# A change to a kernel

A Trainium2 kernel in Tile for eight cores. Each change is traced through the code before it is run; then its result is given, and at the end why.

## The inputs

From the reference program:

~~~python
D_MODEL = 4096
BATCH = 1
SEQ = 256
DEPTH = 1
MIX_WIDTH = D_MODEL
CONV_WIDTH = MIX_WIDTH // 2
ATTN_WIDTH = MIX_WIDTH - CONV_WIDTH
HEAD_DIM = 128
N_Q_HEADS = ATTN_WIDTH // HEAD_DIM
N_KV_HEADS = max(1, N_Q_HEADS // 4)
GQA_GROUP = N_Q_HEADS // N_KV_HEADS
KV_WIDTH = N_KV_HEADS * HEAD_DIM
WINDOW = 128
BLOCK = 128
DN_ALPHA = (2.0 * DEPTH) ** 0.25
DN_BETA = (8.0 * DEPTH) ** -0.25
LN_EPS = 1e-5
NEG_INF = -1e30
OFF_CB = 0
OFF_CC = OFF_CB + CONV_WIDTH
OFF_CH = OFF_CC + CONV_WIDTH
OFF_CZ = OFF_CH + CONV_WIDTH
OFF_Q = OFF_CZ + CONV_WIDTH
OFF_K = OFF_Q + ATTN_WIDTH
OFF_V = OFF_K + KV_WIDTH
OFF_AZ = OFF_V + KV_WIDTH
PROJ_WIDTH = OFF_AZ + ATTN_WIDTH
kernel_name = "hybrid_shortconv_swa_deepnorm_encoder"
_drawn_inputs = setup_float32
def setup_float32(seed: int = 0) -> dict:
    key = jax.random.key(0)
    ks = jax.random.split(key, 10)
    x = jax.random.normal(ks[0], (BATCH, SEQ, D_MODEL), jnp.float32)
    emb_ln_g = 1.0 + 0.02 * jax.random.normal(ks[1], (D_MODEL,), jnp.float32)
    emb_ln_b = 0.02 * jax.random.normal(ks[2], (D_MODEL,), jnp.float32)
    col_scale = (jnp.ones((PROJ_WIDTH,), jnp.float32)
                 .at[OFF_CH:OFF_CZ].set(DN_BETA)
                 .at[OFF_V:OFF_AZ].set(DN_BETA))
    w_in = (jax.random.normal(ks[3], (DEPTH, D_MODEL, PROJ_WIDTH), jnp.float32)
            * (D_MODEL ** -0.5) * col_scale)
    conv_w = jax.random.normal(ks[4], (DEPTH, 3, CONV_WIDTH), jnp.float32) * (3.0 ** -0.5)
    sink = 0.5 * jax.random.normal(ks[5], (DEPTH, N_Q_HEADS), jnp.float32)
    w_out = (jax.random.normal(ks[6], (DEPTH, MIX_WIDTH, D_MODEL), jnp.float32)
             * (MIX_WIDTH ** -0.5) * DN_BETA)
    ln_g = 1.0 + 0.02 * jax.random.normal(ks[7], (DEPTH, D_MODEL), jnp.float32)
    ln_b = 0.02 * jax.random.normal(ks[8], (DEPTH, D_MODEL), jnp.float32)
    return {"x": x, "emb_ln_g": emb_ln_g, "emb_ln_b": emb_ln_b, "w_in": w_in,
            "conv_w": conv_w, "sink": sink, "w_out": w_out, "ln_g": ln_g, "ln_b": ln_b}
def setup_float32(seed=0):
    import zlib
    import numpy as np
    out = dict(_drawn_inputs(seed))
    spreads = {}
    factors = {'emb_ln_g': 2.707, 'emb_ln_b': 2.752, 'sink': 64.0, 'ln_g': 7.968, 'ln_b': 7.991}
    for name, (base, spread) in spreads.items():
        noise = np.random.default_rng([zlib.crc32(name.encode()), seed]).standard_normal(out[name].shape)
        drawn = base * np.exp(spread * noise) if base else spread * noise
        out[name] = __import__('jax').numpy.asarray(drawn.astype(out[name].dtype))
    for name, factor in factors.items():
        out[name] = (out[name] * factor).astype(out[name].dtype)
    return out
def setup_inputs():
    return {k: jnp.asarray(v).astype(jnp.bfloat16) for k, v in setup_float32(0).items()}
~~~

## The kernel

This version passes the check below.

~~~python
import numpy as np
import concourse.bass as bass
import concourse.tile as tile
from concourse import masks, mybir
from concourse.libnrt import (
    PhysicalAddress,
    get_dma_mask_from_physical,
    logical_to_physical_core_id,
)
FP32 = mybir.dt.float32
BF16 = mybir.dt.bfloat16
ALU = mybir.AluOpType
ACTF = mybir.ActivationFunctionType
AX = mybir.AxisListType
D = 4096
KT = 32
OFF_CB, OFF_CC, OFF_CH, OFF_CZ = 0, 2048, 4096, 6144
OFF_Q, OFF_K, OFF_AZ = 8192, 10240, 11264
EPS = 1e-5
ALPHA = 2.0 ** 0.25
SCALE = 128 ** -0.5
GROUPS = [list(range(8))]
ALL = ("core_a", "core_b", "hbm")
def input_shard_spec():
    return {
        "sink": (None, ALL),
        "conv_w": (None, None, ALL),
        "ln_g": (None, ALL),
        "ln_b": (None, ALL),
        "w_out": (None, None, ALL),
    }
def kernel(tc, ins, outs):
    nc = tc.nc
    x, w_in, w_out = ins["x"], ins["w_in"], ins["w_out"]
    out = outs[0]
    slopes = np.exp2(-8.0 * np.arange(1, 17, dtype=np.float32) / 16).astype(np.float32)
    slope_t = nc.inline_tensor(slopes.reshape(8, 2), name="slopes_t")
    with tc.manual_schedule(), tc.sbuf_pool(name="big", bufs=1) as big, tc.sbuf_pool(
        name="wk", bufs=2
    ) as wk, tc.psum_pool(name="acc", bufs=6) as accp, tc.psum_pool(
        name="tp", bufs=2
    ) as tpp:
        xv = x[0].rearrange("(m p) c -> p m c", p=128)
        xc = big.tile([128, 2, 2, 512], BF16, name="xc", tag="xc")
        xs = big.tile([128, 2, 384], BF16, name="xs")
        def load_x(eng, c, a=0, b=512):
            eng.dma_start(out=xc[:, c, :, a:b], in_=xv[:, :, c * 512 + a : c * 512 + b])
        gbrow = big.tile([64, 128], BF16, name="gbrow")
        load_x(nc.sync, 0, 0, 256)
        load_x(nc.scalar, 0, 256, 512)
        load_x(nc.scalar, 1, 0, 256)
        load_x(nc.scalar, 1, 256, 512)
        nc.gpsimd.dma_start(out=gbrow[0:32, :], in_=ins["emb_ln_g"].rearrange("(k c) -> k c", k=32))
        nc.gpsimd.dma_start(out=gbrow[32:64, :], in_=ins["emb_ln_b"].rearrange("(k c) -> k c", k=32))
        warm = big.tile([128, 512], BF16, name="warm", tag="sb")
        nc.vector.memset(warm[:], 0.0)
        epst = big.tile([128, 1], FP32, name="epst")
        nc.vector.memset(epst[:], EPS)
        actw = big.tile([128, 1], FP32, name="actw")
        nc.scalar.activation(actw[:], epst[:], ACTF.Copy)
        ident = big.tile([128, 128], BF16, name="ident")
        masks.make_identity(nc, ident[:])
        hall = big.tile([128, KT, 258], BF16, name="hall")
        hc = hall[:, 0:8, :]
        hB = [hall[:, 8 + 8 * j : 16 + 8 * j, :] for j in range(3)]
        stx = big.tile([128, 8, 12], FP32, name="stx")
        kvr = big.tile([128, 258], FP32, name="kvr")
        kv2 = big.tile([128, 2, 256], BF16, name="kv2")
        coll_a = tc.collective(
            replica_groups=GROUPS, stream="kv", shared_outs=[*hB, stx[:], kvr[:], kv2[:]], sems=6
        )
        cc = coll_a.__enter__()
        def hT(l):
            return hall[:, l, :]
        def arms(engines=(mybir.EngineType.Pool,)):
            for arm in tc.SwitchCoreId(list(engines), n=128):
                base = arm.logical - arm.logical % 8
                phys = [logical_to_physical_core_id(base + i, arm.node_id_4) for i in range(8)]
                mask = [get_dma_mask_from_physical(p, phys[0]) for p in phys]
                yield arm, arm.logical % 8, phys, mask
        def gather(s, dst, src):
            inc = cc.remote_dma_broadcast_einops(dst, src, remote_sem=s, repeat="R p f -> S p R f")
            cc.wait_inc(s, inc, acquire=[dst])
        def gather_pair(s, pairs):
            inc = 0
            for dst, src in pairs:
                inc += cc.remote_dma_broadcast_einops(dst, src, remote_sem=s, repeat="R p f -> S p R f")
            cc.wait_inc(s, inc, acquire=[dst for dst, _ in pairs])
        def after(later, earlier, why):
            tc.add_manual_dep(
                later.ins,
                earlier.ins.name,
                mybir.DependencyInfo(mybir.DependencyClass.Sync, mybir.DependencyReason.DATA),
                reason=why,
            )
        pid = nc.partition_id()
        qcol = pid * 256
        half = (pid // 2) % 2
        kvcol = (pid % 2) * 512 + (pid // 4) * 256
        wv = w_in[0].rearrange("(kt p) c -> p kt c", p=128)
        wslab = w_in[0][1024:4096, :].rearrange("(r j p) c -> p j r c", r=8, j=3)
        def load_w(dst, off, n, k0, k1):
            if k0 < 8:
                src = wv[:, k0:k1, bass.ds(off, n)]
            else:
                j, r0 = divmod(k0 - 8, 8)
                src = wslab[:, j, r0 : r0 + k1 - k0, bass.ds(off, n)]
            return nc.sync.dma_start(out=dst[:, k0:k1, :], in_=src)
        wq = big.tile([128, KT, 256], BF16, name="wq", tag="wq")
        wkv = big.tile([128, 16, 256], BF16, name="wkv", tag="wkv")
        waz = big.tile([128, KT, 256], BF16, name="waz", tag="waz")
        wconv = [big.tile([128, KT, 256], BF16, name=f"wc{i}") for i in range(4)]
        sink_sb = big.tile([128, 2], BF16, name="sink_sb")
        slope_sb = big.tile([128, 2], FP32, name="slope_sb")
        for c in range(2):
            load_w(wq, OFF_Q + qcol, 256, 2 * c, 2 * c + 2)
            load_w(waz, OFF_AZ + qcol, 256, 2 * c, 2 * c + 2)
            if c == 0:
                nc.sync.dma_start(out=xs[:], in_=xv[:, :, bass.ds(pid * 384 + 1024, 384)])
            early = load_w(wconv[0], OFF_CC + qcol, 256, 2 * c, 2 * c + 2)
        landed = []
        def load_group(c):
            first = None
            for w, off in ((wq, OFF_Q), (waz, OFF_AZ), (wconv[0], OFF_CC)):
                step = 2 if (c, w) == (1, wconv[0]) or (c % 2 == 0 and w is wq) else 4
                for k in range(4 * c, 4 * c + 4, step):
                    if (c, k) == (1, 6):
                        break
                    d = load_w(w, off + qcol, 256, k, k + step)
                    first = first or d
                landed.append(d)
            return first
        load_group(1)
        woA = big.tile([128, 16, 512], BF16, name="woA", tag="wq")
        woC = big.tile([128, 16, 512], BF16, name="woC", tag="waz")
        wov = w_out[0].rearrange("(kt p) c -> p kt c", p=128)
        mhalf = big.tile([128, 2], FP32, name="mhalf")
        nc.vector.memset(mhalf[:], -0.5)
        psg = accp.tile([128, 1024], BF16, name="acc")
        pslab = accp.tile([128, 1024], BF16, name="acc")
        pt1 = accp.tile([128, 1024], BF16, name="acc")
        acc = [accp.tile([128, 512], FP32, name="acc") for _ in range(6)]
        acc[4], acc[5] = acc[5], acc[4]
        def warm_mm(n, c=512):
            for i in range(n):
                nc.tensor.matmul(acc[0][:, 0:c], warm[:, 0:128], warm[:, 0:c], start=True, stop=True)
        warm_mm(5)
        warm_mm(1, 256)
        gT = big.tile([128, KT], FP32, name="gT")
        cen = big.tile([128, 2], FP32, name="cen")
        stats = big.tile([128, 2, 10, 6], FP32, name="stats")
        spare = stats[:].rearrange("p m a f -> p m (a f)")
        for m in range(2):
            nc.vector.tensor_scalar(
                spare[:, m, 0:32], xc[:, 0, m, 0:32], 1.0 / 32, None, op0=ALU.mult, op1=ALU.add, accum_out=cen[:, m : m + 1]
            )
        def center(t, ms=range(2)):
            for m in ms:
                nc.vector.tensor_scalar(t[:, m, :], t[:, m, :], cen[:, m : m + 1], None, op0=ALU.subtract)
        def transp(h, between=None):
            c = h // 2
            kts = (2 * h, 2 * h + 1)
            if h == 1:
                ps = [pt1[:, k * 256 : 256 + k * 256] for k in range(2)]
            else:
                ps = [tpp.tile([128, 1024], BF16, name="tp")[:, 0:256] for k in range(2)]
            for k in range(2):
                o = (h % 2) * 256 + k * 128
                for m in range(2):
                    nc.tensor.transpose(ps[k][:, m * 128 : (m + 1) * 128], xc[:, c, m, o : o + 128], ident[:])
            if between is not None:
                between()
            for k, kt in enumerate(kts):
                if kt in (1, 7):
                    nc.vector.tensor_scalar(hc[:, kt, 0:256], ps[k], gT[:, kt : kt + 1], None, op0=ALU.mult)
                else:
                    nc.scalar.activation(hc[:, kt, 0:256], ps[k], ACTF.Copy, scale=gT[:, kt : kt + 1])
        wtiles = [w[:, :, j * 128 : (j + 1) * 128] for w in (wq, waz, wconv[0]) for j in range(2)]
        def mm1(tiles, k0, k1):
            for i in tiles:
                for k in range(k0, k1):
                    nc.tensor.matmul(
                        acc[i][:, 0:258], wtiles[i][:, k, :], hT(k), start=(k == 0), stop=(k == KT - 1)
                    )
        mv = big.tile([128, 2, 2], FP32, name="mv")
        srow = big.tile([128, 2, 2], FP32, name="srow")
        rstd = srow[:, 1, :]
        sb = big.tile([128, 2, 256], FP32, name="sb", tag="sb")
        gaz = big.tile([128, 2, 256], FP32, name="gaz")
        strow = big.tile([128, 512], FP32, name="strow", tag="xown")
        def stat_rows():
            nc.vector.tensor_copy(stats[:, :, 2:10, :], stx[:].rearrange("p r (m f) -> p m r f", m=2))
            for m in range(2):
                nc.vector.bn_aggr(mv[:, m, :], stats[:, m])
            veps = big.tile([128, 2], FP32, name="veps")
            nc.vector.tensor_scalar(veps[:], mv[:, :, 1], EPS, None, op0=ALU.add)
            nc.gpsimd.tensor_tensor(rstd, veps[:], mhalf[:], op=ALU.pow)
            nc.vector.tensor_scalar(srow[:, 0, :], mv[:, :, 0], -1.0, None, op0=ALU.mult)
            nc.gpsimd.dma_start(
                out=strow[0:1].rearrange("o (p c) -> o p c", c=4),
                in_=srow[:].rearrange("p a m -> p (a m)"),
            )
            nc.gpsimd.partition_broadcast(gaz[:].rearrange("p a t -> p (a t)"), strow[0:1])
            nc.scalar.activation(
                sb[:].rearrange("q a (m p) -> q a m p", m=2),
                gaz[:].rearrange("q j t -> q (j t)").rearrange("q (p a m) -> q a m p", a=2, m=2),
                ACTF.Copy,
            )
        gb_sb = big.tile([128, 2, KT], BF16, name="gb_sb")
        gTs = big.tile([128, 3], FP32, name="gTs")
        hS = big.tile([128, 3, 258], BF16, name="hS")
        stS = big.tile([128, 12], FP32, name="stS")
        oo = [[big.tile([128, 8, 256], BF16, name=f"o{m}{a}") for a in range(2)] for m in range(2)]
        uu = [big.tile([128, 258], FP32, name=f"uu{j}") for j in range(2)]
        for t in uu:
            nc.gpsimd.memset(t[:], 0.0)
        negd = big.tile([128, 512], FP32, name="negd", tag="negd")
        msk = big.tile([128, 512], FP32, name="msk", tag="msk")
        nc.gpsimd.iota(
            negd[:].rearrange("p (m k) -> p m k", m=2),
            pattern=[[128, 2], [-1, 256]],
            base=0,
            channel_multiplier=1,
            allow_small_or_imprecise_dtypes=True,
        )
        nc.gpsimd.tensor_scalar(msk[:], negd[:], 0.0, None, op0=ALU.min)
        gbS = big.tile([128, 3, 2], BF16, name="gbS")
        center(xc[:, 0, :, 0:256])
        center(xc[:, 0, :, 256:512])
        nc.tensor.transpose(psg[:, 0:32], gbrow[0:32, :], ident[0:32, 0:32])
        nc.scalar.activation(gT[:], psg[:, 0:32], ACTF.Copy)
        def spread_gb():
            nc.tensor.transpose(pslab[:, 0:64], gbrow[:], ident[0:64, 0:64])
            center(xc[:, 1, :, 0:256], (0,))
            gb = pslab[:, 0:64].rearrange("p (w k) -> p w k", w=2)
            nc.vector.tensor_copy(hc[:, :, 256:258], gb[:, :, 0:8].rearrange("p w k -> p k w"))
            nc.vector.tensor_copy(gb_sb[:], gb)
        transp(0, spread_gb)
        transp(1)
        center(xc[:, 1, :, 0:256], (1,))
        nc.vector.tensor_copy(gbS[:], gb_sb[:, :, bass.ds(pid * 3 + 8, 3)].rearrange("p w k -> p k w"))
        nc.vector.tensor_copy(gTs[:], gbS[:, :, 0])
        center(xc[:, 1, :, 256:512])
        center(xs[:])
        mm1((0, 1), 0, 2)
        transp(2)
        mm1((2, 3), 0, 2)
        for j in range(3):
            for m in range(2):
                nc.tensor.transpose(
                    pslab[:, j * 256 + m * 128 : j * 256 + (m + 1) * 128],
                    xs[:, m, j * 128 : (j + 1) * 128],
                    ident[:],
                )
        mm1((4,), 0, 2)
        def share(j, d):
            t = nc.vector.tensor_copy(hS[:, j, 256:258], gbS[:, j, :])
            after(t, d, "the weights that are due first load first")
            gather(cc.sems[1 + j], hB[j], hS[:, j, :])
            return t
        def evac_slab(j):
            nc.vector.tensor_scalar(
                hS[:, j, 0:256], pslab[:, j * 256 : (j + 1) * 256], gTs[:, j : j + 1], None, op0=ALU.mult
            )
        evac_slab(0)
        shared = share(0, early)
        evac_slab(1)
        evac_slab(2)
        transp(3)
        mm1((0, 1, 2, 3, 4), 2, 4)
        mm1((5,), 0, 4)
        for m in range(2):
            nc.vector.bn_stats(stS[:, m * 6 : (m + 1) * 6], xs[:, m, :])
        nc.gpsimd.tensor_scalar(negd[:], negd[:], 0.0, None, op0=ALU.max)
        nc.gpsimd.tensor_tensor(negd[:], msk[:], negd[:], op=ALU.subtract)
        for c in range(2, 8):
            if c == 4:
                shared = share(1, landed[3])
                gather(cc.sems[4], stx[:], stS[:])
                for i in range(2):
                    for m in range(2):
                        nc.vector.bn_stats(stats[:, m, i, :], xc[:, i, m, :])
            if c == 6:
                nc.gpsimd.tensor_scalar(msk[:], negd[:], -128.0, -1e32, op0=ALU.is_lt, op1=ALU.mult)
                nc.gpsimd.tensor_tensor(negd[:], negd[:], msk[:], op=ALU.add)
                shared = share(2, landed[9])
                stat_rows()
                for a in range(2):
                    nc.vector.memset(oo[1][a][:, 1:8, :], 0.0)
            if c == 2:
                first = load_w(wconv[0], OFF_CC + qcol, 256, 6, 8)
                load_group(c)
            else:
                first = load_group(c)
            if c % 2 == 0:
                after(first, shared, "a slab goes ahead of the weights it meets")
            if c == 6:
                nc.sync.dma_start(out=sink_sb[:], in_=ins["sink"][:, :].broadcast_to([128, 2]))
                nc.sync.dma_start(out=slope_sb[:], in_=slope_t[bass.ds(pid, 1), :].broadcast_to([128, 2]))
                erow = big.tile([128, 2, 512], BF16, name="erow", tag="msk")
                bc = {}
                for i, nm in enumerate(("emb_ln_g", "emb_ln_b")):
                    nc.sync.dma_start(
                        out=erow[0:1, i, :],
                        in_=ins[nm].rearrange("(o c) -> o c", o=1)[:, bass.ds(pid * 512, 512)],
                    )
                    bc[nm] = big.tile([128, 512], BF16, name="bc_" + nm)
                    nc.gpsimd.partition_broadcast(bc[nm][:], erow[0:1, i, :])
        for c in range(4):
            if c == 0:
                src = wv[:, 0:8, :].rearrange("p (i b) c -> p i b c", b=2)
            else:
                src = wslab[:, c - 1].rearrange("p (i b) c -> p i b c", b=2)
            nc.sync.dma_start(
                out=wkv[:, 4 * c : 4 * c + 4, :],
                in_=src[:, :, bass.ds(half, 1), bass.ds(OFF_K + kvcol, 256)].rearrange("p i b c -> p (i b) c"),
            )
        chain = []
        def shallow(d, n=4):
            if len(chain) >= n:
                after(d, chain[-n], "a shallow queue lets the exchanges through")
            chain.append(d)
        def load_conv(i, k0, k1, n=4):
            off = (OFF_CC, OFF_CH, OFF_CB, OFF_CZ)[i]
            for k in range(k0, k1, n):
                shallow(load_w(wconv[i], off + qcol, 256, k, k + n))
        load_conv(1, 0, 32)
        cwb = big.tile([128, 2, 3], BF16, name="cwb")
        for j in range(2):
            nc.sync.dma_start(
                out=cwb[:, j, :],
                in_=ins["conv_w"][0][:, j * 128 : (j + 1) * 128].rearrange("t p -> p t"),
                allow_slow_non_contiguous=True,
            )
        load_conv(2, 0, 32)
        xown = big.tile([128, 2, 512], BF16, name="xown", tag="xown")
        for m in range(2):
            nc.sync.dma_start(out=xown[:, m, :], in_=xv[:, m, bass.ds(pid * 512, 512)])
        load_conv(3, 0, 32)
        for c in range(1, 8):
            for i in range(0, 6, 2):
                if (c, i) in ((1, 4), (2, 0), (4, 0), (6, 0)):
                    mm1((i, i + 1), 4 * c, 4 * c + 2)
                    mm1((i, i + 1), 4 * c + 2, 4 * c + 4)
                else:
                    mm1((i, i + 1), 4 * c, 4 * c + 4)
        sinkf = big.tile([128, 2], FP32, name="sinkf")
        nc.gpsimd.tensor_scalar(sinkf[:], sink_sb[:], 1.0, None, op0=ALU.mult)
        bias_sb = big.tile([128, 2, 512], FP32, name="bias_sb")
        for j in range(2):
            nc.scalar.activation(bias_sb[:, j, :], negd[:], ACTF.Copy, scale=slope_sb[:, j : j + 1])
        pe_half = (nc.tensor.partition_id() // 2) % 2
        kv_acc = [tpp.tile([128, 512], FP32, name="tp") for _ in range(2)]
        for a in range(2):
            for k in range(16):
                nc.tensor.matmul(
                    kv_acc[a][:, 0:258],
                    wkv[:, k, a * 128 : (a + 1) * 128],
                    hall[:, bass.ds(pe_half + 2 * k, 1), :].rearrange("p o t -> p (o t)"),
                    start=(k == 0),
                    stop=(k == 15),
                )
        def evac(ps, tag):
            gb = wk.tile([128, 2], FP32, name="gb", bufs=4)
            nc.scalar.activation(gb[:], ps[:, 256:258], ACTF.Copy)
            u = wk.tile([128, 256], FP32, name="u", bufs=2)
            nc.vector.scalar_tensor_tensor(
                u[:], sb[:, 0, :], gb[:, 0:1], ps[:, 0:256], op0=ALU.mult, op1=ALU.add
            )
            r = wk.tile([128, 256], FP32, name="r", bufs=3)
            nc.vector.tensor_tensor(r[:], u[:], sb[:, 1, :], op=ALU.mult)
            return r, gb[:, 1:2]
        qT = big.tile([128, 2, 256], BF16, name="qT")
        for j in range(2):
            r, b = evac(acc[j], "q")
            nc.scalar.activation(qT[:, j, :], r[:], ACTF.Identity, bias=b)
        def silu_gate(r, b, dst):
            th = wk.tile([128, 256], FP32, name="th", bufs=1)
            z = wk.tile([128, 256], FP32, name="zz", bufs=1)
            nc.scalar.activation(z[:], r[:], ACTF.Identity, bias=b)
            nc.scalar.activation(th[:], z[:], ACTF.Tanh, scale=0.5)
            nc.vector.scalar_tensor_tensor(dst, th[:], 1.0, z[:], op0=ALU.add, op1=ALU.mult)
        def az_tile(j):
            r, b = evac(acc[2 + j], "az")
            silu_gate(r, b, gaz[:, j, :])
        az_tile(0)
        late = big.tile([128, 2048], FP32, name="late", tag="wkv")
        kvp = late[:, 0:516].rearrange("p (a f) -> p a f", a=2)
        kvs = late[:, 516:774]
        hres = late[:, 774:1798].rearrange("p (m f) -> p m f", m=2)
        for a in range(2):
            nc.scalar.activation(kvp[:, a, :], kv_acc[a][:, 0:258], ACTF.Copy)
        for arm, r_, phys, mask in arms():
            peer = r_ ^ 2
            to = PhysicalAddress.from_phys(phys[peer], node_id=arm.node_id_4)
            mk = get_dma_mask_from_physical(phys[r_], phys[peer])
            cc.remote_dma(
                kvr[:],
                kvp[:, 1 - (r_ // 2) % 2, :],
                remote_sem=cc.sems[5],
                pid=to.pnc,
                routing_id=to.rid,
                dma_engine_mask=mk,
            )
            inc = bin(get_dma_mask_from_physical(phys[peer], phys[r_])).count("1")
            cc.wait_inc(cc.sems[5], inc, acquire=[kvr[:]])
        cvc = [None, None]
        hh = [None, None]
        def cc_tile(j, a):
            r, b = evac(a, "cc")
            t = wk.tile([128, 256], FP32, name="cc_sb")
            nc.scalar.activation(t[:], r[:], ACTF.Identity, bias=b)
            cvc[j] = t
        az_tile(1)
        cc_tile(0, acc[4])
        nc.vector.tensor_tensor(
            kvs, kvp[:, bass.ds(half, 1), :].rearrange("p o f -> p (o f)"), kvr[:], op=ALU.add
        )
        r, b = evac(kvs, "kv")
        nc.vector.tensor_scalar(
            kv2[:, bass.ds(pid % 2, 1), :].rearrange("p o f -> p (o f)"), r[:], b, None, op0=ALU.add
        )
        for arm, r_, phys, mask in arms():
            peer = r_ ^ 1
            to = PhysicalAddress.from_phys(phys[peer], node_id=arm.node_id_4)
            mk = get_dma_mask_from_physical(phys[r_], phys[peer])
            cc.remote_dma(
                kv2[:, r_ % 2, :],
                kv2[:, r_ % 2, :],
                remote_sem=cc.sems[0],
                pid=to.pnc,
                routing_id=to.rid,
                dma_engine_mask=mk,
            )
            inc = bin(get_dma_mask_from_physical(phys[peer], phys[r_])).count("1")
            cc.wait_inc(cc.sems[0], inc, acquire=[kv2[:]])
        coll_a.__exit__(None, None, None)
        y_all = big.tile([128, 4, 8, 256], BF16, name="y_all")
        st_all = [big.tile([128, 8, 2, 6], FP32, name=f"st_all{m}") for m in range(2)]
        coll_b = tc.collective(
            replica_groups=GROUPS,
            shared_outs=[y_all[:], st_all[0][:], st_all[1][:], *[t[:] for p in oo for t in p]],
            sems=8,
        )
        cc = coll_b.__enter__()
        cwf = big.tile([128, 2, 3], FP32, name="cwf")
        nc.vector.tensor_copy(cwf[:], cwb[:])
        for k in range(0, 16, 2):
            shallow(nc.sync.dma_start(out=woA[:, k : k + 2, :], in_=wov[:, 16 + k : 18 + k, :]))
        def conv_mm(i, j, k0=0, k1=KT, a=None):
            if a is None:
                a = accp.tile([128, 512], FP32, name="acc")
            for k in range(k0, k1):
                nc.tensor.matmul(
                    a[:, 0:258],
                    wconv[i][:, k, j * 128 : (j + 1) * 128],
                    hT(k),
                    start=(k == 0),
                    stop=(k == KT - 1),
                )
            return a
        def load_woC(k, n=2):
            return nc.sync.dma_start(out=woC[:, k : k + n, :], in_=wov[:, k : k + n, :])
        for k in range(0, 12, 2):
            shallow(load_woC(k), 6 if k >= 10 else 4)
        cc_tile(1, acc[5])
        kT, vT = kv2[:, 0, :], kv2[:, 1, :]
        mean = big.tile([128, 2], FP32, name="mean")
        nc.gpsimd.tensor_tensor(mean[:], mv[:, :, 0], cen[:], op=ALU.add)
        rsa = big.tile([128, 2], FP32, name="rsa")
        nc.gpsimd.tensor_scalar(rsa[:], rstd, ALPHA, None, op0=ALU.mult)
        ab = big.tile([128, 512], FP32, name="ab", tag="negd")
        nc.gpsimd.tensor_scalar(ab[:], bc["emb_ln_b"][:], ALPHA, None, op0=ALU.mult)
        for m in range(2):
            nc.gpsimd.tensor_scalar(
                hres[:, m, :], xown[:, m, :], mean[:, m : m + 1], rsa[:, m : m + 1], op0=ALU.subtract, op1=ALU.mult
            )
            nc.gpsimd.tensor_tensor(hres[:, m, :], hres[:, m, :], bc["emb_ln_g"][:], op=ALU.mult)
            nc.gpsimd.tensor_tensor(hres[:, m, :], hres[:, m, :], ab[:], op=ALU.add)
        hlo = big.tile([128, 2, 72], BF16, name="hlo")
        nc.gpsimd.tensor_copy(hlo[:, 0, :], hres[:, 1, 440:512])
        nc.gpsimd.tensor_tensor(hlo[:, 1, :], hres[:, 1, 440:512], hlo[:, 0, :], op=ALU.subtract)
        def ch_gate(j, a):
            r, b = evac(a, "ch")
            nc.vector.scalar_tensor_tensor(uu[j][:, 1:257], r[:], b, cvc[j][:], op0=ALU.add, op1=ALU.mult)
        def ch_taps(j):
            ut = uu[j]
            cv = wk.tile([128, 256], FP32, name="cv")
            nc.vector.tensor_scalar(cv[:], ut[:, 0:256], cwf[:, j, 0:1], None, op0=ALU.mult)
            nc.vector.scalar_tensor_tensor(cv[:], ut[:, 1:257], cwf[:, j, 1:2], cv[:], op0=ALU.mult, op1=ALU.add)
            nc.vector.scalar_tensor_tensor(cv[:], ut[:, 2:258], cwf[:, j, 2:3], cv[:], op0=ALU.mult, op1=ALU.add)
            cvc[j] = cv
        def cb_tile(j, a):
            r, b = evac(a, "cb")
            h = wk.tile([128, 256], FP32, name="hcb")
            nc.vector.scalar_tensor_tensor(h[:], r[:], b, cvc[j][:], op0=ALU.add, op1=ALU.mult)
            hh[j] = h
        ch0 = conv_mm(1, 0)
        ch1 = conv_mm(1, 1)
        ch_gate(0, ch0)
        cb0 = conv_mm(2, 0, 0, 8)
        vtok = big.tile([128, 2, 128], BF16, name="vtok")
        psb = accp.tile([128, 1024], BF16, name="acc")
        for kblk in range(2):
            nc.tensor.transpose(
                psb[:, kblk * 128 : (kblk + 1) * 128], vT[:, kblk * 128 : (kblk + 1) * 128], ident[:]
            )
        nc.scalar.activation(vtok[:].rearrange("p a d -> p (a d)"), psb[:, 0:256], ACTF.Copy)
        s_sb = bias_sb[:].rearrange("p j (m k) -> p j m k", m=2)
        for j in range(2):
            ps = tpp.tile([128, 512], FP32, name="tp")
            for m in range(2):
                nc.tensor.matmul(
                    ps[:, m * 256 : (m + 1) * 256],
                    qT[:, j, m * 128 : (m + 1) * 128],
                    kT,
                    start=True,
                    stop=True,
                )
            nc.vector.scalar_tensor_tensor(
                bias_sb[:, j, :], ps[:], SCALE, bias_sb[:, j, :], op0=ALU.mult, op1=ALU.add
            )
        mx = big.tile([128, 2, 2], FP32, name="mx")
        for j in range(2):
            nc.vector.tensor_reduce(mx[:, j, :], s_sb[:, j], axis=AX.X, op=ALU.max)
        nm = big.tile([128, 2, 2], FP32, name="nm")
        esum = big.tile([128, 2, 2], FP32, name="esum")
        esink = big.tile([128, 2, 2], FP32, name="esink")
        pbf = big.tile([128, 2, 2, 256], BF16, name="pbf")
        for j in range(2):
            nc.vector.tensor_scalar(
                nm[:, j, :], mx[:, j, :], sinkf[:, j : j + 1], -1.0, op0=ALU.max, op1=ALU.mult
            )
        ch_gate(1, ch1)
        for j in range(2):
            nc.scalar.activation(esink[:, j, :], nm[:, j, :], ACTF.Exp, bias=sinkf[:, j : j + 1])
            for m in range(2):
                nc.scalar.activation(
                    pbf[:, j, m, :],
                    s_sb[:, j, m, :],
                    ACTF.Exp,
                    bias=nm[:, j, m : m + 1],
                    accum_out=esum[:, j, m : m + 1],
                )
        den = big.tile([128, 2, 2], FP32, name="den")
        nc.vector.tensor_tensor(den[:], esum[:], esink[:], op=ALU.add)
        rden = big.tile([128, 2, 2], FP32, name="rden")
        nc.vector.reciprocal(rden[:], den[:])
        for j in range(2):
            for m in range(2):
                nc.vector.tensor_scalar(
                    pbf[:, j, m, :], pbf[:, j, m, :], rden[:, j, m : m + 1], 0.5, op0=ALU.mult, op1=ALU.mult
                )
        ch_taps(0)
        ch_taps(1)
        cb_tile(0, conv_mm(2, 0, 8, KT, cb0))
        cb1 = conv_mm(2, 1)
        pT = big.tile([128, 2, 2, 256], BF16, name="pT", tag="xc")
        for j in range(2):
            psb = tpp.tile([128, 1024], BF16, name="tp")
            for kblk in range(2):
                for m in range(2):
                    nc.tensor.transpose(
                        psb[:, kblk * 256 + m * 128 : kblk * 256 + (m + 1) * 128],
                        pbf[:, j, m, kblk * 128 : (kblk + 1) * 128],
                        ident[:],
                    )
            nc.scalar.activation(pT[:, j].rearrange("p a q -> p (a q)"), psb[:, 0:512], ACTF.Copy)
        cz0 = conv_mm(3, 0, 0, 12)
        yA = big.tile([128, 2, 256], BF16, name="yA")
        ps = tpp.tile([128, 512], FP32, name="tp")
        for j in range(2):
            for kblk in range(2):
                nc.tensor.matmul(
                    ps[:, j * 256 : (j + 1) * 256],
                    vtok[:, kblk, :],
                    pT[:, j, kblk, :],
                    start=(kblk == 0),
                    stop=(kblk == 1),
                )
        nc.vector.tensor_tensor(
            yA[:].rearrange("p j q -> p (j q)"), ps[:], gaz[:].rearrange("p j q -> p (j q)"), op=ALU.mult
        )
        gather_pair(cc.sems[0], [(y_all[:, j], yA[:, j, :]) for j in range(2)])
        cb_tile(1, cb1)
        for j in range(2):
            r, b = evac(conv_mm(3, 0, 12, KT, cz0) if j == 0 else conv_mm(3, 1), "cz")
            gz = wk.tile([128, 256], FP32, name="gz", bufs=1)
            silu_gate(r, b, gz[:])
            yC = wk.tile([128, 256], BF16, name="yC")
            last_y = nc.vector.scalar_tensor_tensor(yC[:], gz[:], 0.5, hh[j][:], op0=ALU.mult, op1=ALU.mult)
            gather(cc.sems[1 + j], y_all[:, 2 + j], yC[:])
        for k in range(12, 16):
            after(load_woC(k, 1), last_y, "the last exchange of y goes first")
        for nm, parts in (("ln_g", 1), ("ln_b", 2)):
            t = big.tile([128, 512], BF16, name="bc_" + nm)
            for i in range(parts):
                w = 512 // parts
                sl = slice(i * w, (i + 1) * w)
                d = nc.sync.dma_start(out=t[:, sl], in_=ins[nm][:, sl].broadcast_to([128, w]))
                after(d, last_y, "the last exchange of y goes first")
            bc[nm] = t
        sqd = big.tile([128, 1], FP32, name="sqd")
        nc.scalar.activation(sqd[:], epst[:], ACTF.Sqrt)
        ng = big.tile([128, 512], BF16, name="ng")
        nc.gpsimd.tensor_scalar(ng[:], bc["ln_g"][:], -1.0, None, op0=ALU.mult)
        zp = [[accp.tile([128, 512], FP32, name="acc") for _ in range(2)] for _ in range(2)]
        cut = ((0, 256, 512), (0, 440, 512))
        def mm3(m, a, ks, rs=range(8)):
            c0, c1 = cut[m][a : a + 2]
            for r_ in rs:
                for k in ks:
                    nc.tensor.matmul(
                        zp[m][a][:, 0 : c1 - c0],
                        y_all[:, k, r_, m * 128 : (m + 1) * 128],
                        (woA if k < 2 else woC)[:, (k % 2) + 2 * r_, c0:c1],
                        start=(k == 0 and r_ == 0 and (m, a) != (1, 1)),
                        stop=(k == 3 and r_ == 7),
                    )
        zz = [big.tile([128, 512], FP32, name=f"z{m}", tag=("xown", "negd")[m]) for m in range(2)]
        st = [big.tile([128, 2, 6], FP32, name=f"st{m}") for m in range(2)]
        def add_res(m, a):
            if (m, a) == (1, 1):
                return nc.vector.bn_stats(st[m][:, a, :], zp[1][1][:, 0:72])
            sl = slice(cut[m][a], cut[m][a + 1])
            nc.vector.tensor_tensor(zz[m][:, sl], zp[m][a][:, 0 : sl.stop - sl.start], hres[:, m, sl], op=ALU.add)
            return nc.vector.bn_stats(st[m][:, a, :], zz[m][:, sl])
        zg = [big.tile([128, 512], FP32, name=f"zg{m}", tag=("sb", "kvs")[m]) for m in range(2)]
        mvz = [big.tile([128, 2], FP32, name=f"mvz{m}") for m in range(2)]
        rz = [big.tile([128, 1], FP32, name=f"rz{m}") for m in range(2)]
        def share_stats(m):
            gather(
                cc.sems[3 + m],
                st_all[m][:].rearrange("p r a f -> p r (a f)"),
                st[m][:].rearrange("p a f -> p (a f)"),
            )
        def scale_g(m, a):
            sl = slice(cut[m][a], cut[m][a + 1])
            z = zp[1][1][:, 0:72] if (m, a) == (1, 1) else zz[m][:, sl]
            nc.vector.tensor_tensor(zg[m][:, sl], z, bc["ln_g"][:, sl], op=ALU.mult)
        def norm_stats(m):
            nc.vector.bn_aggr(mvz[m][:], st_all[m][:].rearrange("p r a f -> p (r a f)"))
            nc.scalar.activation(rz[m][:], mvz[m][:, 1:2], ACTF.Sqrt, bias=epst[:])
        om_t = big.tile([128, 2, 256], BF16, name="om", tag="msk")
        om = [om_t[:, a, :] for a in range(2)]
        def shift(eng, m, a):
            sl = slice(a * 256, (a + 1) * 256)
            eng.scalar_tensor_tensor(
                zg[m][:, sl], ng[:, sl], mvz[m][:, 0:1], zg[m][:, sl], op0=ALU.mult, op1=ALU.add
            )
        def norm(m):
            for a in range(2):
                sl = slice(a * 256, (a + 1) * 256)
                shift(nc.vector, m, a)
                if a == 0:
                    nc.vector.reciprocal(rz[m][:], rz[m][:])
                nc.vector.scalar_tensor_tensor(
                    om[a] if m == 0 else oo[1][a][:, 0, :], zg[m][:, sl], rz[m][:], bc["ln_b"][:, sl], op0=ALU.mult, op1=ALU.add
                )
        parts = ((0, 1, 4), (0, 4, 6), (0, 6, 8), (1, 1, 4), (1, 4, 6), (1, 6, 8))
        early_stores = [(0, a, r, r + 4) for a in range(2) for r in (0, 4)] + [(1, 0, 0, 1)]
        late_stores = [(1, a, r0, r1) for a, r0, r1 in parts]
        part_sems = (0, 1, 2, 3, 6, 7)
        def store(m, a, r0, r1, eng=nc.sync):
            dst = out[0, m * 128 : (m + 1) * 128, :].rearrange("p (r f) -> p r f", r=8)
            return eng.dma_start(out=dst[:, r0:r1, a * 256 : (a + 1) * 256], in_=oo[m][a][:, r0:r1])
        def send(m, engines, stores):
            for arm, r_, phys, mask in arms(engines):
                to = PhysicalAddress.from_phys(phys[0], node_id=arm.node_id_4)
                if r_ == 0:
                    store(1, 1, 0, 1, nc.gpsimd)
                for i, (a, r0, r1) in enumerate(parts):
                    if r_ == 0:
                        inc = sum(bin(mk).count("1") for mk in mask[r0:r1])
                        cc.wait_inc(cc.sems[part_sems[i]], inc, acquire=[oo[m][a][:, r0:r1, :]])
                    elif r0 <= r_ < r1:
                        cc.remote_dma(
                            oo[m][a][:, r_, :],
                            oo[m][a][:, 0, :],
                            remote_sem=cc.sems[part_sems[i]],
                            pid=to.pnc,
                            routing_id=to.rid,
                            dma_engine_mask=mask[r_],
                        )
                if r_ == 0:
                    stores()
        def mm3s(m, ks):
            for a in range(2):
                mm3(m, a, ks)
        mm3s(0, (0,))
        mm3s(0, (1,))
        for i in range(2):
            nc.tensor.matmul(zp[1][1][:, 0:72], ident[:], hlo[:, i, :], start=(i == 0), stop=False)
        mm3(1, 0, (0,))
        for k, a, r0, r1 in ((2, 0, 0, 6), (2, 1, 0, 6), (3, 0, 0, 6), (3, 1, 0, 4)):
            mm3(0, a, (k,), range(r0, r1))
        mm3(0, 0, (2, 3), range(6, 8))
        mm3(0, 1, (3,), range(4, 6))
        mm3(0, 1, (2, 3), range(6, 8))
        add_res(0, 0)
        add_res(0, 1)
        share_stats(0)
        scale_g(0, 0)
        scale_g(0, 1)
        for a in range(2):
            if a == 1:
                mm3(1, a, (0,))
            mm3(1, a, (1,))
            mm3(1, a, (2,))
            mm3(1, a, (3,))
        norm_stats(0)
        norm(0)
        gather_pair(cc.sems[5], [(oo[0][a][:], om[a]) for a in range(2)])
        add_res(1, 0)
        last = add_res(1, 1)
        share_stats(1)
        scale_g(1, 0)
        scale_g(1, 1)
        norm_stats(1)
        norm(1)
        for t in (om_t[0:1, 0, 0:1], om_t[0:1, 1, 0:1], st[0][0:1, 0, 0:1], st[1][0:1, 0, 0:1]):
            nc.gpsimd.memset(t, 0.0)
        send(
            1,
            (mybir.EngineType.Pool, mybir.EngineType.SP),
            lambda: [
                after(store(*t), last, "the statistics go out first") for t in early_stores + late_stores
            ],
        )
        coll_b.__exit__(None, None, None)
~~~

## The check

Each version is built for the chip and then run in the instruction-level simulator with its race detector on. The run must end, and the outputs must be finite and agree with the reference within bounds. A version can fail by a data race, a semaphore race, a deadlock, NaN or inf, wrong values, a read of memory that it has not written, or a refusal by the build. The simulator fills memory that was never written with NaN and refuses most reads of bytes that still belong to an earlier tile. Tile gives a tile its slot at its first write; tiles of one tag take their slots in the order in which the code first writes them, while other ready work may be reordered; a deadlock over slots is found when the kernel is built.

## Change 1, to the kernel above

~~~diff
--- before.py
+++ after.py
@@ -669,9 +669,14 @@
                 to = PhysicalAddress.from_phys(phys[0], node_id=arm.node_id_4)
                 if r_ == 0:
                     store(1, 1, 0, 1, nc.gpsimd)
+                else:
+                    i = next(i for i, (a, r0, r1) in enumerate(parts) if a == 1 and r0 <= r_ < r1)
+                    cc.remote_sem_update(
+                        cc.sems[part_sems[i]], pid=to.pnc, routing_id=to.rid, dma_engine_mask=mask[r_]
+                    )
                 for i, (a, r0, r1) in enumerate(parts):
                     if r_ == 0:
-                        inc = sum(bin(mk).count("1") for mk in mask[r0:r1])
+                        inc = (1 + a) * sum(bin(mk).count("1") for mk in mask[r0:r1])
                         cc.wait_inc(cc.sems[part_sems[i]], inc, acquire=[oo[m][a][:, r0:r1, :]])
                     elif r0 <= r_ < r1:
                         cc.remote_dma(
~~~

### Trace

1. Two additions, both in `send`.
 - Hunk line A: for `r_ != 0`, a generator picks `i` in `parts` with `a == 1` and `r0 <= r_ < r1`. Then `cc.remote_sem_update(cc.sems[part_sems[i]], ...)` targets core 0 through `to` with `mask[r_]`.
 - Hunk line B: the wait count on core 0 becomes `(1 + a) * sum(...)`.
 - Touched: semaphores 3, 6 and 7 of `coll_b` on core 0. No buffer, PSUM bank, tag or shape changes.

2. Index of the picked part. `parts` has `a == 1` at indices 3 (ranks 1-3), 4 (ranks 4-5) and 5 (ranks 6-7). Rank 1 gives i=3, semaphore 3; rank 4 gives i=4, semaphore 6; rank 7 gives i=5, semaphore 7. Ranks 1 to 7 are all covered, so `next` always finds an element. The comprehension's `a, r0, r1` are local to it, and `i` is rebound by the following `for`. `to` is assigned above the branch. `sems=8` allows index 7.

3. Counts on core 0. For `a == 0`, the factor is 1, and the only senders are the `remote_dma` calls on semaphores 0, 1 and 2: unchanged. For `a == 1`, part 3 waits for 2 × (popcount of masks 1, 2 and 3). Ranks 1, 2 and 3 each issue one update and one `remote_dma` on semaphore 3, both with `mask[r_]`. The passing code counts a `remote_dma` as the mask's popcount; if the update, carrying the same mask, likewise counts one per engine, the sum is exact. Parts 4 and 5 work the same way with two ranks each. The body of `remote_sem_update` is not printed, so its increment per mask bit rests on the mask argument; a count of one per call would leave the wait short for ever.

4. Could the early update let core 0 read `oo[1][1]` before the data lands? The updates leave before the data. Taking part 3 with p bits per mask, three updates supply 3p of the required 6p. The remaining 3p can come only from the three data transfers. The Trainium skill's page on DMA warns that an intermediate value does not tell which bytes landed, but the wait here demands the whole count, with no spare increments. Every transfer must have posted all its increments, so the stores that follow see landed rows.

5. Could an update reach semaphore 3 while it still serves the first statistics exchange? `share_stats(0)` uses `cc.sems[3 + m]`, hence semaphore 3, and a stray increment there could meet that wait early. Unlike the data transfer, the update reads nothing from `norm(1)`, so the ordering must come from the queue. `arms()` for the key-value exchanges switches only Pool and contains `wait_inc`, which places those waits on Pool; `gather` uses the same call. On core 0, Pool therefore passes the semaphore 3 wait before it issues `share_stats(1)`. On rank 1, Pool passes its wait on semaphore 4, whose count includes core 0's broadcast, before the memsets and the `send` switch. The chain is: core 0 wait on 3, core 0 broadcast of `st[1]`, rank 1 wait on 4, rank 1 update. A late rank's update is ordered equally, and semaphores 6 and 7 have no earlier use.

6. Neighbours on Pool for a sending rank: four memsets, then the update, then one `remote_dma` for `a == 0` and one for `a == 1`. The update waits on nothing of core 0 beyond step 5, so no new cycle arises. The memsets on `om_t` and `st` still hold Pool until the outgoing reads finish. On core 0, `store(1, 1, 0, 1, nc.gpsimd)` stays first and its waits follow in the same order: 0, 1, 2, 3, 6, 7.

7. Could two increments from one rank on one semaphore be confused? Update and data may land in either order on different engines. Only the total is awaited, and no second wait on semaphores 3, 6 or 7 follows in `coll_b`, so neither order matters. The skill's hang page ties remote writes to trouble only beside crossbar transposes; this kernel transposes on TensorE, and the `conv_w` load is a rearranged plain copy.

8. Weighing. No value, buffer or store is altered. The riskiest new access is the update on semaphore 3, closed by `share_stats(1)` following `share_stats(0)` on core 0's Pool queue and by rank 1's own wait on semaphore 4. The remaining doubt is the increment size of `remote_sem_update`; a mismatch would hang core 0. The shared mask makes the doubled count the consistent reading, so a pass is forecast.

Verdict before the run: it passes the check (chance of passing: 70 in 100).

### Result

The version failed with a semaphore race.

~~~text
concourse.bass_interp.WorkerRaceCondition: Worker process crashed during simulation: 1 (exit code 1)
Worker 1 raised bass_rust.SemaphoreRace: core 2 (I-1764) increments semaphore 102:collective_1_88 from 32 to 48 and is ordered neither after DVE (I-7009)'s wait for it >= 32 nor after core 2 (I-1642) (incremented it to 18), core 7 (I-1642) (incremented it to 20), core 0 (I-1642) (incremented it to 22), core 4 (I-1642) (incremented it to 24), core 3 (I-1642) (incremented it to 26), core 1 (I-1642) (incremented it to 28), core 6 (I-1642) (incremented it to 30), core 5 (I-1642) (incremented it to 32), which that wait counted: on hardware it may land first and be what that wait saw instead.
~~~

## Trying a fix

Core 2's increment I-1764, 32 to 48, is likely the new `cc.remote_sem_update`: rank 2 picks part 3, so `cc.sems[3]` on core 0. The DVE wait for 32 counted one increment of 2 from each of eight cores, 16 to 32, which fits `share_stats(0)`; the earlier 16 is not itemised. By default `cc.wait_inc` holds no engine itself; here readers of `st_all` wait, so step 5's chain through Pool does not exist. The memsets before `send` wait for core 2's own sends, never for core 0's `norm_stats(0)`. The update must follow data that core 0 sends after that DVE wait, such as that of its `share_stats(1)`. Every sender's first `remote_dma` reads `oo[1][0]` from `norm(1)`, which reads `mvz[1]` and `rz[1]`, and `norm_stats(1)` made those from `st_all[1]`. Placing the update behind it orders all three parts and keeps it ahead of its own part's data.

~~~diff
--- before.py
+++ after.py
@@ -670,9 +670,4 @@
                 if r_ == 0:
                     store(1, 1, 0, 1, nc.gpsimd)
-                else:
-                    i = next(i for i, (a, r0, r1) in enumerate(parts) if a == 1 and r0 <= r_ < r1)
-                    cc.remote_sem_update(
-                        cc.sems[part_sems[i]], pid=to.pnc, routing_id=to.rid, dma_engine_mask=mask[r_]
-                    )
                 for i, (a, r0, r1) in enumerate(parts):
                     if r_ == 0:
@@ -680,4 +675,8 @@
                         cc.wait_inc(cc.sems[part_sems[i]], inc, acquire=[oo[m][a][:, r0:r1, :]])
                     elif r0 <= r_ < r1:
+                        if a == 1:
+                            cc.remote_sem_update(
+                                cc.sems[part_sems[i]], pid=to.pnc, routing_id=to.rid, dma_engine_mask=mask[r_]
+                            )
                         cc.remote_dma(
                             oo[m][a][:, r_, :],
~~~

Pool issues the update after the `a == 0` transfer, whose source needs core 0's second statistics, and core 0 sent those after its DVE wait. Each rank from 1 to 7 still sends one update and one transfer on its `a == 1` semaphore, so the doubled counts stay. The remaining risks are that the update adds something other than the mask's popcount, or that Pool order is not honoured between the transfer's wait and the update. Chance of passing: 77 in 100.

The patched version passed the check.

The run confirms the new place in Pool's queue and the doubled counts by mask bits; the patched version was not run on a chip. It cures the race and keeps each update ahead of its own part's data, but gives up sending it ahead of the `a == 0` data. "The update must follow data" is too strong: slots 6 and 7 have no earlier wait in `coll_b`. Hence ranks 4 to 7 gain order they did not need.

## Why change 1 failed

The deciding rule comes from the tools: a remote increment left out of a wait's count must be ordered after that wait or after the increments it counted. Before the change, slot 3's data had that order through `oo[1][1][:, 0, :]`.

On a chip no run shows harm: before the update, core 2's Pool memset of `st[1]` follows core 2's receipt of all eight `st[0]` pushes, and nothing printed shows their legs to core 0 lagging that long, so only the checker objects.

The trace in hindsight. Step 5 asked the right question about semaphore 3 and closed it wrongly. It said that `arms()` "contains `wait_inc`, which places those waits on Pool", without checking that a wait declared with `acquire=[dst]` executes on any engine. By default `cc.wait_inc` executes nothing: this core's later accesses to the buffers in `acquire=` wait for the count. `cc.remote_sem_update(` names no buffer, so no acquired buffer holds it directly; the memset of `st[1]` ahead of it on Pool follows only this rank's own receipt of `st[0]`, not core 0's wait.

Step 4's "no spare increments" covered only the final wait, and step 7 looked only for waits that follow, not the earlier one on the same slot. Step 3's doubled count was not what failed: the patched version keeps it and passes. Step 8 repeated step 5's false closure when it called the update on semaphore 3 "closed" by `share_stats(1)` on Pool's queue and by rank 1's wait on semaphore 4. Steps 1 and 2 hold as far as they go. Step 6 is right about what a sending rank issues, but it treats core 0's declared waits as work in Pool's queue, as step 5 does; it is the stores of the acquired rows that wait.

To carry over. When a bare remote signal is added on a reused semaphore slot, list every earlier wait on that slot at the receiver and show that the signal is ordered after that wait, or after the increments it counted; a default `wait_inc` call printed before the signal does not give that order by itself.
